# A change to a kernel

A Trainium2 kernel in raw Bass. Each change is traced through the code before it is run; then its result is given, and at the end why.

## The inputs

From the reference program:

~~~python
D_MODEL = 1024
BATCH = 1
SEQ = 512
DEPTH = 1
D_MIX = D_MODEL
ATT_WIDTH = D_MIX // 2
POOL_WIDTH = D_MIX - ATT_WIDTH
HEAD_DIM = 64
N_HEADS = ATT_WIDTH // HEAD_DIM
IDX_HEADS = 4
IDX_DIM = 64
IDX_ROPE_DIM = 32
INDEX_TOPK = 256
POOL_WINDOWS = (2, 4, 8, 16)
N_POOL_GROUPS = len(POOL_WINDOWS)
POOL_CH = POOL_WIDTH // N_POOL_GROUPS
D_FF = 2816
ROPE_THETA = 10000.0
NORM_EPS = 1e-6
Q_BLOCK = 128
IN_SPLITS = (ATT_WIDTH, ATT_WIDTH, ATT_WIDTH, IDX_HEADS * IDX_DIM, IDX_DIM, IDX_HEADS, POOL_WIDTH)
IN_COLS = sum(IN_SPLITS)
GRID_W = 64
CTX_LEN = 256
A_HEADS = 8
A_KV_HEADS = 2
A_GROUPS = A_HEADS // A_KV_HEADS
B_HEADS = 8
B_KV_HEADS = 2
B_GROUPS = B_HEADS // B_KV_HEADS
WINDOW = 128
BLOCK = 128
CONV_WIDTH = 3
LN_EPS = 1e-5
QK_EPS = 1e-6
N_MOD = 6
DEEPNORM_ALPHA = (2.0 * DEPTH) ** 0.25
DEEPNORM_BETA = (8.0 * DEPTH) ** -0.25
OFF_QA = 0
OFF_KA = OFF_QA + A_HEADS * HEAD_DIM
OFF_VA = OFF_KA + A_KV_HEADS * HEAD_DIM
OFF_QB = OFF_VA + A_KV_HEADS * HEAD_DIM
def setup_inputs(seed=0):
    out = dict(first_inputs(seed))
    for name, value in second_inputs(seed + 1).items():
        if name != "x":
            out[name + "_2"] = value
    return out
def setup_inputs(seed=0):
    import zlib
    import numpy as np
    out = dict(_drawn_inputs(seed))
    spreads = {}
    factors = {'ffn1_norm': 4.541,
     'mix_norm': 3.858,
     'q_norm': 8.0,
     'k_norm': 8.0,
     'ffn2_norm': 7.579,
     'ctx_2': 8.0,
     'c_ctx_2': 4.854,
     'b_mod_2': 6.121,
     'b_in_2': 8.0,
     'attn_sink_2': 8.0,
     'q_norm_g_2': 8.0,
     'k_norm_g_2': 8.0,
     'w_branch_a_2': 2.715,
     'w_branch_b_2': 3.194,
     'ln1_b_2': 2.873,
     'conv_b_2': 8.0,
     'ln2_b_2': 2.851}
    for name, (base, spread) in spreads.items():
        noise = np.random.default_rng([zlib.crc32(name.encode()), seed]).standard_normal(out[name].shape)
        drawn = base * np.exp(spread * noise) if base else spread * noise
        out[name] = jnp.asarray(drawn.astype(out[name].dtype))
    for name, factor in factors.items():
        out[name] = (out[name] * factor).astype(out[name].dtype)
    return out
~~~

## The kernel

This version passes the check below. Parts that the changes do not touch are left out, as marked.

~~~python
from contextlib import ExitStack
import numpy as np
import concourse.bass as bass
from concourse import mybir
F32 = mybir.dt.float32
F32R = mybir.dt.float32r
I32 = mybir.dt.int32
ALU = mybir.AluOpType
ACT = mybir.ActivationFunctionType
AX_X = mybir.AxisListType.X
P = 128
D = 1024
S = 512
KT = D // P
ST = S // P
FF = 2816
NF = FF // P
CTX = 256
CT = CTX // P
HS = S // 2
DH = 64
NH = 8
ATT = NH * DH
NKV = 2
IDX_HEADS, IDX_DIM, IDX_ROT = 4, 64, 32
# ... lines 26 to 48 left out
N_CONST = _at
# ... lines 50 to 62 left out
    before = np.where(col >= row, np.float32(0), neg)
    after = np.where(col <= row, np.float32(0), neg)
# ... lines 65 to 111 left out
def _build(nc, t, stack):
    stages = []
    def stage(name, slabs, width, sources):
        base = sum(s["slabs"] for s in stages)
# ... lines 116 to 130 left out
    def rows(name, w, first, width, per):
# ... lines 132 to 148 left out
    lower, upper = slice(0, DH), slice(DH, P)
# ... lines 150 to 164 left out
    def sb(name, cols, dt=F32):
        return stack.enter_context(nc.sbuf_tensor(name, [P, cols], dt))
# ... lines 167 to 172 left out
        base, size = first_byte[room]
# ... lines 174 to 192 left out
    const = at("const", ("const", 0), N_CONST)
# ... lines 194 to 210 left out
    sink = sb("sink", 2 * NH)
    kHA = at("kHA", ("kv", 0), NKV * (CTX + S), F32R)
    kHB = at("kHB", ("kv", 1536), NKV * (CTX + S), F32R)
    kLA = at("kLA", ("free", 8320 - NKV * (CTX + S)), NKV * (CTX + S), F32R)
    kLB = at("kLB", ("rope", 0), NKV * (CTX + S), F32R)
# ... lines 216 to 221 left out
    stat = sb("stat", 4 * 32)
# ... lines 223 to 229 left out
    ident = cv("ident")
# ... lines 231 to 265 left out
    prob2B += [at(f"prob2B{n + 4}", ("free", 8320 - NKV * (CTX + S) + n * S), S) for n in range(3)]
# ... lines 267 to 269 left out
    total2B += [at(f"total2B{n + 2}", ("const", CONST["causal"][0] + n * S), S) for n in range(2)]
    shifted_q = [at(f"shifted_q{n}", ("stats", n * S), S, F32R) for n in range(3)]
    shifted_q += [at("shifted_q3", ("free", ST * 1536), S, F32R)]
    qB0 = at("qB0", ("raw", 3 * SLAB), NH * P, F32R)
    qA1 = at("qA1", ("raw", 2 * SLAB), NH * P, F32R)
# ... lines 275 to 281 stand in the diff
    tC = at("tC", ("free", ST * 1536 + 1536), 640)
    gates = at("gates", ("hid", 0), 16 * S)
    qA = at("qA", ("act", 0), NH * S, F32R)
    qB = at("qB", ("act", NH * S), NH * S, F32R)
    qA0 = at("qA0", ("const", CONST["cos1"][0]), NH * P, F32R)
# ... lines 287 to 300 left out
    ps = stack.enter_context(nc.psum_tensor("ps", [P, 8, 512], F32))
# ... lines 302 to 312 left out
    cleared = sem("cleared")
    hi_ready = sem("hi_ready")
    lo_ready = sem("lo_ready")
# ... lines 316 to 343 left out
    att_qk, q2_rot, q2_T, q2_hi, q2_lo, k2_hi = (sem(n) for n in ("att_qk", "q2_rot", "q2_T", "q2_hi", "q2_lo", "k2_hi"))
    logit, probs, prob_T, probT_a, probT_v, pv, attn_out = (sem(n) for n in (
        "logit", "probs", "prob_T", "probT_a", "probT_v", "pv", "attn_out"))
    lg_done, lg_max, shift_ready, shift_T, shift_row = (sem(n) for n in (
        "lg_done", "lg_max", "shift_ready", "shift_T", "shift_row"))
    q_copied, sink_diag, tables2 = sem("q_copied"), sem("sink_diag"), sem("tables2")
# ... lines 350 to 353 left out
    sink_sum, sink_exp = sem("sink_sum"), sem("sink_exp")
    low_zero = sem("low_zero")
# ... lines 356 to 367 left out
    def units1():
        for tile in range(ST):
            for head in range(NH):
                w = P * (tile + 1)
                half = (slice(0, DH), slice(DH, P))[head % 2]
                yield dict(W=w, bank=head % 4,
                           product=(qT1[half, (tile % 2 * 4 + head // 2) * P:][:, 0:P],
# ... lines 375 to 379 left out
    TILES2 = 2 * ST
    def wide(T):
        return T >= ST
# ... lines 383 to 387 left out
        return None if wide(T) or b not in (T + 1, T + 3) or b < CT else (T + 1, T + 3).index(b)
    STEPS2 = [(T, s) for T in range(TILES2) for s in range(len(key_blocks(T)))]
    STEP_OF = {ts: i for i, ts in enumerate(STEPS2)}
    def last_step(T):
        return len(key_blocks(T)) - 1
    ROOM0 = (0, 0, 0, 1, 0, 1, 0, 1)
    def room_of(n):
        T, head = divmod(n, NH)
        context, band = head // 4 * (CTX + S), cv("band")
        near, odd = context + CTX + (T - 1) * P, n % 2
        if wide(T):
            return odd * 1024, [(context, 512), (context + 512, 256)], None
        if T == 0:
            return ROOM0[head] * 512, [(near + P, 256), (context, 256)], band[:, P:5 * P]
        if T == ST - 1:
            return odd * 1024, [(context, 256), (near, 256)], band[:, 3 * P:7 * P]
# ... lines 404 to 419 stand in the diff
        return TURN_PARTS.index((n, branch)) + 1
# ... lines 421 to 442 stand in the diff
    MOD_FIRST = {("f1", 2): 4, ("f2", 0): 7, ("f2", 1): 11}
    CTX_SUMS = {("f1_down0", 1, 0): 0, ("f1_up1", 0, 0): 1, ("f1_up1", 2, 0): 2, ("f1_down1", 0, 1): 3}
    ACT_BEFORE = {"f1": 0, "f2": 2 * KT, "f3": 5 * KT}
    SILU_BEFORE = {f"f{a}_up{n}": NF * (a - 1) + f0 for a in (1, 2) for n, (f0, _) in enumerate(PARTS)}
# ... lines 447 to 462 left out
    GROUPS1 = len(group1) // NH
# ... lines 464 to 472 left out
    flat = ps[:].rearrange("p b n -> p (b n)")
# ... lines 474 to 482 left out
        if T in QUERY_HOME:
# ... lines 484 to 500 left out
    def turned(n, branch):
        what, h, q = TURNS2[n]
        own, other = (lower, upper) if branch == 0 else (upper, lower)
# ... lines 504 to 550 left out
    def _(sp):
# ... lines 552 to 559 left out
        def slab(st, i, j, first=False):
            if not first:
                sp.wait_ge(lo_ready, (i * 4 + (st["base"] + j - 3)) * 2)
            if st["name"] == "merge" and isinstance(i, int) and i == 0 and j >= 2:
                sp.wait_ge(total_done, ST)
                if j == 3:
                    sp.wait_ge(turned_qk, 2 * STEP_OF[ST, last_step(ST)] + 2)
            if st["name"] == "merge" and i == 1 and j == 0:
                sp.wait_ge(turned_qk, 2 * STEP_OF[ST + 1, last_step(ST + 1)] + 2)
# ... lines 569 to 582 left out
        for st in stages:
            begun = 0
            if st["name"] == "f1_up0":
# ... lines 586 to 588 left out
                sp.wait_ge(cleared, 1)
# ... lines 590 to 598 left out
            if st["name"] == "f2_up2":
                sp.wait_ge(mod_cols, 12)
                sp.dma_start(bias2[:], t["b_in_2"][0:1, 0:1536].broadcast_to([P, 1536])).then_inc(bias_in, 16)
            if st["name"] == "f3_up1":
                sp.wait_ge(slab_done, stage_of["f3_up0"]["base"])
                sp.dma_start(ln2_gB[:], t["ln2_g_2"].broadcast_to([P, D])).then_inc(gb_in, 16)
                sp.dma_start(ln2_bB[:], t["ln2_b_2"].broadcast_to([P, D])).then_inc(gb_in, 16)
# ... lines 606 to 612 left out
    @block.gpsimd
    def _(pool):
        nc.gpsimd.memset(vec_rows[:], 0.0).then_inc(cleared, 1)
# ... lines 616 to 621 stand in the diff
            for j in slots:
                a, w = j * SLAB, st["width"]
                for n, b in [(n, a + n * (w // 2)) for n in halves]:
                    pool.wait_ge(hi_ready, i * 8 + ((st["base"] + j) * 2 + n + 1))
                    nc.gpsimd.tensor_tensor(wL[:, b:b + w // 2], raw[:, b:b + w // 2], wH[:, b:b + w // 2].bitcast(F32),
                                            ALU.subtract).then_inc(lo_ready, 1)
# ... lines 628 to 631 left out
        G = nc.gpsimd
        def pooling(g):
# ... lines 634 to 645 left out
            head = pool_head[:, 0:w - 1]
# ... lines 647 to 650 left out
            G.tensor_copy(u[:, 0:w - 1], head).then_inc(pooled, 1)
            pool.wait_ge(pooled, g + 1)
        def key_turned(q):
            pool.wait_ge(qk_sq, q + 1)
            rotated(G, link, k1, 1, q, sq)
        def key_scaled(q):
            pool.wait_ge(k_scaled, 1)
            times_scale(G, k1, k_scale, q).then_inc(k_rot, 1)
        def zero_halves(buf, w, done):
            heads = buf[:].rearrange("p (a b s) -> p a b s", b=2, s=w)
            G.memset(heads[upper, :, 0, :], 0.0).then_inc(done, 1)
            G.memset(heads[lower, :, 1, :], 0.0).then_inc(done, 1)
            pool.wait_ge(done, 2)
        def normal_low(n):
            half, k = n // KT, n % KT
            pool.wait_ge(shifted, n + 1)
# ... lines 667 to 672 stand in the diff
            total, first = total2(T, kv), 1 if wide(T) else 0
            pool.wait_ge(prob_ready, 2 * STEP_OF[T, e] + kv + 1)
            if e > first:
                pool.wait_ge(added_p, added_to(T, e - 1, kv))
            elif not wide(T):
                pool.wait_ge(sink_diag, 2 * T + kv + 1)
            elif T >= ST + 2:
                pool.wait_ge(total_done, T - 1)
            before = prob2(T, 0, kv) if wide(T) and e == first else total
            G.tensor_tensor(total[:], before[:], prob2(T, e, kv)[:], ALU.add).then_inc(added_p, 1)
        def attended_low(what, n):
            pool.wait_ge(attn_high, highs_to(what, n))
            G.tensor_tensor(attended(attnL, what, n), attended(attnT, what, n), attended(actH, what, n).bitcast(F32),
                            ALU.subtract).then_inc(attn_low, 1)
        for st in stages:
# ... lines 688 to 693 left out
            elif st["name"] == "v":
# ... lines 695 to 701 left out
                for q in (2, 3):
                    key_turned(q)
                    key_scaled(q)
                    rotated(G, link, q1, 0, q, sq)
                    times_scale(G, q1, q_scale, q).then_inc(q_rot, 1)
            else:
                if st["name"] == "merge":
                    pool.wait_ge(q2_rot, 1)
# ... lines 710 to 715 stand in the diff
                    zero_halves(qiT, S, qi_zero)
                begun = 0
# ... lines 718 to 731 stand in the diff
                    begun = 1
                if st["name"] == "f3_up0":
                    lows(st, 0, slots=(0, 1))
# ... lines 735 to 749 left out
    def _(pe):
        def product(out, a, b, first, last):
            return nc.tensor.matmul(out, a, b, start=first, stop=last)
# ... lines 753 to 766 left out
        def feature_tiles(name, opH, opL, ready, K=KT, drained=drained_v, after=None, late=None, peel=0, during=None, tail=None,
                          first=None, paired=False):
            st = stage_of[name]
            def body(i, js=range(SLOTS)):
                for j in js:
                    pe.wait_ge(drained, i * 4 + (drain_base[name] + j - 3))
                    for k in range(K):
                        if k in (0, K // 2):
                            pe.wait_ge(lo_ready, i * 8 + ((st["base"] + j) * 2 + (1 if k == 0 else 2)))
# ... lines 776 to 802 left out
        def slab_pair(name, ready, K, after=None):
            st, d0 = stage_of[name], drain_base[name]
            for ks in (range(K - 1), (K - 1,)):
                for j in range(2):
                    for k in ks:
                        if k == 0:
                            pe.wait_ge(lo_ready, (st["base"] + j + 1) * 2)
# ... lines 810 to 819 left out
        def token_tiles(name, width, bank0, before, after=None, tiles=None, inside=None, bank_free=None):
            st = stage_of[name]
            before()
            for j in range(SLOTS):
                for kk in range(2):
                    k, a = 2 * j + kk, j * SLAB + kk * width
                    pe.wait_ge(lo_ready, (st["base"] + j) * 2 + kk + 1)
# ... lines 827 to 853 left out
        nc.tensor.transpose(bank(1, KT), vec_rows[0:KT, 0:P], ident[0:KT, 0:KT]).then_inc(gain_T, 1)
# ... lines 855 to 1070 left out
        def idx_score(n):
            q, head = n // IDX_HEADS + 1, n % IDX_HEADS
# ... lines 1073 to 1082 left out
        for j in range(SLOTS):
            pe.wait_ge(lo_ready, (st["base"] + j + 1) * 2)
# ... lines 1085 to 1114 left out
        def tile_turn(q):
            if q:
                pe.wait_ge(qk_out, 2 * q)
            if q > 1:
                pe.wait_ge(attn_out, q - 1)
# ... lines 1120 to 1133 left out
        def during1(n):
# ... lines 1135 to 1139 left out
            if n in EARLY_TURN:
                if EARLY_TURN[n] == 0:
                    pe.wait_ge(hid_ready, NF + 4)
                    pe.wait_ge(attn_out, GROUPS1 - 1)
# ... lines 1144 to 1153 left out
        def logit_pair(n):
# ... lines 1155 to 1158 left out
            for u in group1[n:n + 2]:
                q, keys = u["product"]
                product(bank(u["bank"], u["W"]), q, keys, True, True).then_inc(att_qk, 1)
# ... lines 1162 to 1173 left out
        def first_attention():
            def values(n):
                u = group1[n]
                g, head = n // NH, n % NH
                pe.wait_ge(probT_a, n + 1)
                if n == 0:
                    pe.wait_ge(drained_a, drain_base["v"] + 4)
                if V_TURNS[n + 1] > 0:
                    pe.wait_ge(probT_v, V_TURNS[n + 1])
                if head == 0 and g >= 2:
                    pe.wait_ge(attn_out, g - 1)
                for b, v in enumerate(u["v"]):
                    mm = product(bank(6 + g % 2, DH, head * DH), probT1[:, (n % 2) * 768 + b * P:][:, 0:P], v,
                                 b == 0, b == len(u["v"]) - 1)
                mm.then_inc(pv, 1)
            for n in range(len(group1)):
# ... lines 1190 to 1192 left out
                if n > 0:
                    values(n - 1)
                during1(n)
            values(len(group1) - 1)
# ... lines 1197 to 1202 stand in the diff
            elif n == NH + 1:
                pe.wait_ge(drained_a, drain_base["gates"] + 16)
            elif n in (1, 2, NH):
                pe.wait_ge(lg_max, n)
            else:
                pe.wait_ge(lg_max, n - 1)
            if n in TURNED_FOR:
                pe.wait_ge(q2_lo, TURNED_FOR[n])
            at_col, pieces, _ = room_of(n)
            own = queries(T, head // 4)[:, head % 4, :]
            for key, w in pieces:
                out = flat[:, at_col:at_col + w]
                if wide(T):
# ... lines 1216 to 1247 stand in the diff
            out, m = four_heads(bank(4 + kv)), mask_block(T, e)
            product(out, kH[:, a:a + P], queries(T, kv), True, False)
            mm = product(bank(4 + kv), kL[rows, a:a + P], shifted_q[T % 2 * 2 + kv][rows, :], False, m is None)
            if m is not None:
                mm = product(out, maskR[:, m * P:(m + 1) * P], identR[:].unsqueeze(1).broadcast_to([P, 4, P]), False, True)
            mm.then_inc(turned_qk, 1)
        def step_values(T, e):
            v, b = (vB if wide(T) else vA), key_blocks(T)[e]
            pe.wait_ge(prob_ready, 2 * STEP_OF[T, e] + 2)
            if e == 0 and T == 0:
                pe.wait_ge(q2_lo, parts_to(6, 1))
            elif e == 0:
# ... lines 1260 to 1264 left out
        def totals_spread(T):
            if wide(T):
                pe.wait_ge(added_v, 2 * (T - ST) + 2)
            else:
                pe.wait_ge(added_p, added_to(T, last_step(T), 1))
            if T == 0:
                pe.wait_ge(q2_lo, parts_to(9, 1))
            else:
                pe.wait_ge(attn_out, GROUPS1 + T)
            for kv, half in enumerate((lower, upper)):
                mm = product(ps[half, 6, :], unit[:], total2(T, kv)[:], True, True)
            mm.then_inc(total_done, 1)
        def second_attention():
            for T, e in STEPS2:
# ... lines 1279 to 1285 left out
                elif T > 0:
                    shift_rows(T, 1)
                    for before in LAST_VALUES[last_step(T - 1) + 1]:
                        step_values(T - 1, before)
                turned_logits(T, e, 1)
                for n in soon[:1] if e == 0 else ():
                    logits2(n)
                for n in soon[1:2]:
                    logits2(n)
                if e > 0:
                    if T > 0 and e == TOTAL_AT[T]:
                        totals_spread(T - 1)
                    for before in VALUES_AT[last_step(T) + 1].get(e, ()):
                        step_values(T, before)
                if (T, e) in TURN_AT:
# ... lines 1301 to 1308 stand in the diff
            for k in ks:
                if j == 0 and k < 4:
                    pe.wait_ge(hid_ready, NF + 4 + k + 1)
# ... lines 1312 to 1315 left out
        def first_out1():
            base = stage_of["out1"]["base"]
            pe.wait_ge(logit, len(group1))
            pe.wait_ge(lo_ready, (base + 1) * 2)
            out1_part(0, range(4, KT))
            pe.wait_ge(attn_out, GROUPS1)
            for k in range(4):
                attn1_turn(k, (ST - 1,)).then_inc(at_T, 1)
            pe.wait_ge(lo_ready, (base + 4) * 2)
# ... lines 1325 to 1339 left out
        def turn2(n):
            what, h, q = TURNS2[n]
            before = [m for m in range(n) if TURN_BANK[m] == TURN_BANK[n]]
            if before:
                pe.wait_ge(q2_lo, parts_to(before[-1], 1))
# ... lines 1345 to 1351 stand in the diff
                src = [nat[:, m * 1536 + (NH + h) * P:] for m in range(ST)]
            else:
                src = [kctx[:, (m % 2 * NKV + m // 2) * P:] for m in range(4)]
            for m in range(4):
                mm = nc.tensor.transpose(bank(TURN_BANK[n], P, m * P), src[m][:, 0:P], ident)
            mm.then_inc(q2_T, 1)
        def first_turns(j, k):
            if (j, k) == (0, 1):
                pe.wait_ge(drained_v, drain_base["merge"])
                pe.wait_ge(q2_rot, 1)
# ... lines 1362 to 1369 stand in the diff
        def merge_part(j, ks):
            pe.wait_ge(lo_ready, (merge_base + j + 1) * 2)
            for k in ks:
                if j == 0:
                    pe.wait_ge(attn_low, len(HIGHS) if k >= 4 else highs_to("tile", 3))
                a = j * SLAB + k * P
                mm = split_product(bank(j + 4 * (k // 4)), wH[:, a:a + P], wL[:, a:a + P],
                                   actH[:, k * S:(k + 1) * S], attnL[:, k * S:(k + 1) * S], k % 4 == 0, k % 4 == 3)
            return mm
# ... lines 1379 to 1388 stand in the diff
        for j in range(SLOTS):
            pe.wait_ge(lo_ready, (merge_base + 4 + j + 1) * 2)
            pe.wait_ge(drained_v, drain_base["merge"] + j + 1)
# ... lines 1392 to 1423 left out
    def _(act):
        chain = Chain(act, a_step)
        link = chain.link
        act.dma_start(ident, t["const"][:, 0:P]).then_inc(const_in, 16)
        act.wait_ge(cleared, 1)
# ... lines 1429 to 1436 left out
        def split(st, i, j):
# ... lines 1438 to 1443 left out
            for b in (a, a + w // 2):
                nc.scalar.activation(wH[:, b:b + w // 2], raw[:, b:b + w // 2], ACT.Copy).then_inc(hi_ready, 1)
# ... lines 1446 to 1465 left out
        nc.scalar.activation(gain0[:], bank(1, KT), ACT.Copy).then_inc(gain_ready, 1)
        act.wait_ge(gain_ready, 1)
        def half_of_first_slab(half, landed):
            act.wait_ge(landed, 16)
            nc.scalar.activation(wH[:, half * 512:half * 512 + 512], raw[:, half * 512:half * 512 + 512],
                                 ACT.Copy).then_inc(hi_ready, 1)
        for k in range(KT):
            act.wait_ge(xT, k + 1)
            nc.scalar.activation(tile(actH, k), bank(X_BANK[k]), ACT.Copy, scale=gain0[:, k:k + 1]).then_inc(act_hi, 1)
# ... lines 1475 to 1486 left out
        act.dma_start(const[:, P:], t["const"][:, P:]).then_inc(tables_in, 16)
        for dst, src in ((gain1[:, 0:DH], t["q_norm"]), (gain1[:, DH:], t["k_norm"]),
# ... lines 1489 to 1491 left out
            act.dma_start(dst, src.broadcast_to([P, src.shape[1]])).then_inc(misc_in, 16)
# ... lines 1493 to 1503 left out
        def silu(name):
            def drain(i, j):
# ... lines 1506 to 1508 left out
                else:
                    f = i * 2 + j // 2
                    act.wait_ge(h_ready, f + (SILU_BEFORE[name] + 1))
                    nc.scalar.activation(tile(hidH, f), h[:], ACT.Copy).then_inc(h_high, 1)
            return drain
        def normed(name, gain, acc0):
            def drain(i, j):
                m = i * 4 + j
                act.wait_ge(drained_v, i * 4 + (drain_base[name] + j + 1))
                nc.scalar.activation(tile(actH, m), tile(x, m), ACT.Copy, scale=col(gain, m)).then_inc(act_hi, 1)
# ... lines 1519 to 1535 left out
        def token_stage(name, bank0, into, width, wait=None, first=None, order=range(ST)):
# ... lines 1537 to 1546 left out
            for q in order:
                if name == "v":
                    act.wait_ge(v_block, q + 1)
                nc.scalar.activation(into[:, q * width:(q + 1) * width], bank(bank0 + q, width), ACT.Copy,
                                     scale=rn[:, q:q + 1]).then_inc(drained_a, ST // len(order))
# ... lines 1552 to 1570 left out
        for j in range(SLOTS):
# ... lines 1572 to 1574 left out
            nc.scalar.activation(tile(u_pool, j), bank(j), ACT.Copy).then_inc(drained_a, 1)
            split(stage_of["k"], 0, j)
            if j == 1:
                act.wait_ge(idx_T, 1)
                for half in (lower, upper):
                    nc.scalar.activation(kiT[half, :], ps[0:DH, 6, :], ACT.Copy).then_inc(idx_keys, 1)
# ... lines 1581 to 1585 left out
        def tile_columns(q):
            into = (qT1[:, q % 2 * 4 * P:][:, 0:4 * P].rearrange("p (a s) -> p a s", a=4),
                    kT1[:].rearrange("p (a s) -> p a s", a=4)[:, :, q * P:(q + 1) * P])
            for n, b in enumerate(TURN1_BANK[q]):
                act.wait_ge(qk_T, 2 * q + n + 1)
                nc.scalar.activation(into[n], bank(b).rearrange("p (a s) -> p a s", a=4), ACT.Copy).then_inc(qk_out, 1)
        def pool_high(g):
            act.wait_ge(pool_mm, g + 1)
            nc.scalar.activation(tile(hidH, 4 + g), bank(POOL_BANK[g]), ACT.Copy,
                                 scale=col("pool_scale", g)).then_inc(pool_hi, 1)
# ... lines 1596 to 1602 left out
        def exps(n):
# ... lines 1604 to 1606 left out
            nc.scalar.activation(p, p, ACT.Exp, scale=-1.0, bias=stat[:, c:c + 1],
                                 accum_out=stat[:, 32 + c:33 + c]).then_inc(probs, 1)
# ... lines 1609 to 1614 left out
        def first_attention():
            def copy(n):
# ... lines 1617 to 1620 left out
                nc.scalar.activation(probT1[:, (n % 2) * 768:][:, 0:w], bank(4, w), ACT.Copy).then_inc(probT_a, 1)
# ... lines 1622 to 1627 left out
        for k in range(4):
            act.wait_ge(at_T, k + 1)
            nc.scalar.activation(tile(hidH, k), bank(AT1_BANK[k]), ACT.Copy).then_inc(at_hi, 1)
# ... lines 1631 to 1643 left out
        def gate(i, j):
            act.wait_ge(slab_done, i * 4 + (stage_of["gates"]["base"] + j + 1))
            nc.scalar.activation(tile(gates, i * 4 + j), bank(j), ACT.Sigmoid,
                                 bias=col("b_gate", i * 4 + j)).then_inc(drained_a, 1)
        def turned_high(n, branch):
            act.wait_ge(q2_T, n + 1)
            src, high, _, copy = turned(n, branch)
            nc.scalar.activation(high, src, ACT.Copy).then_inc(q2_hi, 1)
            if copy is not None:
# ... lines 1653 to 1683 stand in the diff
                act.wait_ge(turned_qk, 2 * STEP_OF[T - 2, last_step(T - 2)] + kv + 1)
            act.wait_ge(q2_hi, parts_to(2 * T + 3 + kv, 0) if 0 < T < ST else parts_to(2 + kv, 0) if T == 0 else len(TURN_PARTS))
            nc.scalar.activation(four_heads(shifted_q[T % 2 * 2 + kv][rows, :]), queries(T, kv)[rows], ACT.Copy).then_inc(q_copied, 1)
        def sink_term(T, kv):
            a = 64 + T % 2 * NH + 4 * kv
            act.wait_ge(sink_sum, 2 * T + kv + 1)
            nc.scalar.activation(stat[:, a:a + 4], stat[:, a:a + 4], ACT.Exp).then_inc(sink_exp, 1)
# ... lines 1691 to 1693 left out
            for m in range(4):
                ins = nc.scalar.activation(total2(T, kv)[:, m * P:(m + 1) * P], ident, ACT.Copy, scale=stat[:, a + m:a + m + 1])
            ins.then_inc(sink_diag, 1)
        def values_copied(T):
            act.wait_ge(step_pv, STEP_OF[T, last_step(T)] + 1)
            nc.scalar.activation(result(attnT, T), four_heads(bank(7)), ACT.Copy).then_inc(values_out, 1)
        def attended_high(what, n):
            act.wait_ge(attn_out, GROUPS1 + (ST if what == "tile" else n + 1))
            nc.scalar.activation(attended(actH, what, n), attended(attnT, what, n), ACT.Copy).then_inc(attn_high, 1)
        def turned_probs(T, e, kv):
            i = STEP_OF[T, e]
            act.wait_ge(turned_qk, 2 * i + kv + 1)
            if e + STEP_OF[T, 0] - STEP_OF[T // ST * ST, 0] >= 4:
                t, b = STEPS2[i - 4]
                act.wait_ge(step_pv, i - 3)
                if b == last_step(t) and wide(t):
                    act.wait_ge(added_v, 2 * (t - ST) + kv + 1)
                else:
                    act.wait_ge(added_p, added_to(t, max(b, 1) if wide(t) else b, kv))
            nc.scalar.activation(prob2(T, e, kv)[:], bank(4 + kv), ACT.Exp, scale=DH ** -0.5).then_inc(prob_ready, 1)
        def second_attention():
            for T, e in STEPS2:
# ... lines 1716 to 1721 stand in the diff
                    for branch in range(2):
# ... lines 1723 to 1736 stand in the diff
        slabs("gates", 0, gate, last=last_gates)
        second_attention()
        values_copied(TILES2 - 1)
        attended_high(*HIGHS[-1])
# ... lines 1741 to 1743 left out
        slabs("merge", 0, nothing)
# ... lines 1745 to 1848 left out
    def _(dve):
        chain = Chain(dve, v_step)
        link = chain.link
        V = nc.vector
# ... lines 1853 to 2081 left out
        for head in range(IDX_HEADS):
            half = (lower, upper)[head % 2]
            V.tensor_copy(qiT[half, head * S + P:(head + 1) * S], ps[half, 4 + head // 2, P:S]).then_inc(idx_cols, 1)
        def mask_of(q):
            return work[:, P * (q * (q + 1) // 2 - 1):][:, 0:P * (q + 1)]
        for n in range((ST - 1) * IDX_HEADS):
            q, head = n // IDX_HEADS + 1, n % IDX_HEADS
# ... lines 2089 to 2138 left out
        def masked(n, src):
# ... lines 2140 to 2143 left out
            V.tensor_tensor_reduce(out=prob_of(n)[:, 0:u["W"]], in0=src, in1=u["mask"],
                                   scale=-(DH ** -0.5), scalar=3e38, op0=ALU.add, op1=ALU.min,
                                   accum_out=stat[:, c:c + 1]).then_inc(logit, 1)
        def first_attention():
# ... lines 2148 to 2157 left out
            def normalise(g):
# ... lines 2159 to 2163 left out
                V.tensor_tensor(u["out"].rearrange("p (h d) -> p h d", h=NH),
                                bank(6 + g % 2).rearrange("p (h d) -> p h d", h=NH),
                                inverse.unsqueeze(2).broadcast_to([P, NH, DH]), ALU.mult).then_inc(attn_out, 1)
# ... lines 2167 to 2176 left out
            normalise(GROUPS1 - 1)
        def maximum(n):
            T, head = divmod(n, NH)
            at_col, pieces, mask = room_of(n)
# ... lines 2181 to 2214 stand in the diff
            dve.wait_ge(added_p, added_to(T, e - 1, kv))
            V.tensor_tensor(total[:], total[:], prob2(T, e, kv)[:], ALU.add).then_inc(added_v, 1)
        def normalise2(T):
            into, sums = result(attnT, T), four_heads(bank(6))
            dve.wait_ge(total_done, T + 1)
            V.reciprocal(sums, sums).then_inc(inverted, 1)
            dve.wait_ge(inverted, T + 1)
# ... lines 2222 to 2238 stand in the diff
                    shift_spread(T, 1)
                if e == last_step(T) and T + 1 < TILES2:
                    shift_spread(T + 1, 0)
                if (T, e) in LOWS_BEFORE:
                    for branch in range(2):
                        turned_low(LOWS_BEFORE[T, e], branch)
                if e == 0 and wide(T - 1):
                    for kv in range(NKV):
# ... lines 2247 to 2253 stand in the diff
                        turned_low(LOWS_AFTER[T, e], branch)
            for kv in range(NKV):
                last_add(TILES2 - 1, kv)
            normalise2(TILES2 - 1)
# ... lines 2258 to 2264 left out
        for n, (f0, nf) in enumerate(PARTS):
# ... lines 2266 to 2314 left out
        dve.wait_ge(drained_v, drain_base["merge"])
# ... lines 2316 to 2333 left out
        def turned_low(n, branch):
            src, high, low, copy = turned(n, branch)
            dve.wait_ge(q2_hi, parts_to(n, branch))
            if copy is not None:
                dve.wait_ge(k2_hi, KEYS_TO[parts_to(n, branch) - 1])
            V.tensor_tensor(low, src, high.bitcast(F32), ALU.subtract).then_inc(q2_lo, 1)
# ... lines 2340 to 2342 left out
        def merge(i):
            for j in range(SLOTS):
                m = i * 4 + j
                dve.wait_ge(slab_done, i * 4 + (stage_of["merge"]["base"] + j + 1))
                link(V.tensor_tensor(mA[:], bank(j), tile(gates, m), ALU.mult))
                V.tensor_tensor(mB[:], bank(4 + j), tile(gates, m + 8), ALU.mult).then_inc(drained_v, 1)
                dve.wait_ge(drained_v, i * 4 + (drain_base["merge"] + j + 1))
# ... lines 2350 to 2378 left out
        base, acc0 = 3 * KT, ACC_TOTAL[2]
# ... lines 2380 to 2610 left out
def kernel(**inputs):
# ... lines 2612 to 2620 left out
    t["const"] = nc.dram_tensor("in_const", (P, N_CONST), F32, kind="ExternalInput").ap()
# ... lines 2622 to 2625 left out
~~~

## The check

Each version is built for the chip and then run in the instruction-level simulator with its race detector on. The run must end, and the outputs must be finite and agree with the reference within bounds. A version can fail by a data race, a semaphore race, a deadlock, NaN or inf, wrong values, a read of memory that it has not written, or a refusal by the build. The simulator fills memory that was never written with NaN and refuses most reads of bytes that still belong to an earlier tile.

## Change 1, to the kernel above

~~~diff
--- before.py
+++ after.py
@@ -275,7 +275,7 @@
     qB1 = at("qB1", ("raw", 0), NH * P, F32R)
     identR = at("identR", ("const", CONST["causal"][0]), P, F32R)
     maskR = at("maskR", ("const", CONST["sin2"][0]), 2 * P, F32R)
-    neg_max = sb("neg_max", 2 * NH, F32R)
+    neg_max = sb("neg_max", 20, F32R)
     unit = sb("unit", DH)
     nat = at("nat", ("free", 0), ST * 1536)
     bias2 = at("bias2", ("free", ST * 1536), 1536)
@@ -404,16 +404,18 @@
         return odd * 1024 + P, [(near, 384), (context, 256)], band[:, 0:5 * P]
     def shift_col(T, kv):
         return (4 + kv) * 512 if T == 0 else 6 * 512 + kv * P
+    def maxima_of(T, kv):
+        return neg_max[:, 10 * (T % 2) + 5 * kv:][:, 0:5]
     def four(T):
-        return slice(0, 4) if wide(T) else slice(DH, DH + 4)
+        return slice(0, 5) if wide(T) else slice(DH, DH + 5)
     TURNS2 = ([("c", 0, 0), ("k", 0, 0), ("q", 0, 0), ("q", 1, 0), ("k", 1, 0)]
               + [("q", h, q) for q in range(1, ST) for h in range(2)])
     TURN_BANK = [4, 5, 6, 7, 4, 6, 7] + 4 * [6]
-    TURN_AT = {(0, 0): 7, (0, 1): 8, (1, 0): 9, (1, 2): 10}
+    TURN_AT = {(0, 0): 7, (0, 1): 8, (1, 0): 9, (1, 4): 10}
     EARLY_PARTS = ([(0, 0), (1, 0), (2, 0), (3, 0), (0, 1), (1, 1), (2, 1), (3, 1)]
                    + [(n, branch) for n in range(4, 7) for branch in range(2)])
-    LOWS_BEFORE = {(1, 3): 10}
-    LOWS_AFTER = {(0, 0): 7, (0, 1): 8, (1, 0): 9}
+    LOWS_BEFORE = {(0, 1): 7, (0, 2): 8}
+    LOWS_AFTER = {(1, 0): 9, (1, 4): 10}
     TURN_PARTS = EARLY_PARTS + [(n, branch) for n in range(7, len(TURNS2)) for branch in range(2)]
     KEYS_TO = [sum(TURNS2[n][0] != "q" for n, _ in TURN_PARTS[:e + 1]) for e in range(len(TURN_PARTS))]
     def parts_to(n, branch):
@@ -421,22 +423,26 @@
     TURNED_FOR = {0: parts_to(2, 0), 4: parts_to(4, 0), NH: parts_to(5, 0), NH + 4: parts_to(6, 0),
                   2 * NH: parts_to(7, 0), 2 * NH + 4: parts_to(8, 0), 3 * NH: parts_to(9, 0), 3 * NH + 4: parts_to(10, 0),
                   4 * NH: len(TURN_PARTS)}
-    EARLY_TURNS = {(0, 1): (0, 1, 2, 3), (1, 1): (4,), (1, 6): (5,), (2, 5): (6,)}
-    EARLY_LOGITS = {(1, 3): 0, (1, 5): 1, (1, 7): 2, (2, 1): 3, (2, 3): 4, (2, 4): 5, (2, 6): 6, (2, 7): 7, (3, 7): NH}
-    EARLY_ROWS = {(3, 1): 0, (3, 5): 1}
-    AHEAD = ([[1, 2], [3, 4], [5, 6], [7]], [[], [0, 1, 2], [3, 4, 5], [6], [7]], [[0], [1, 2, 3], [4, 5], [6], [7]],
-             [[0], [1, 2, 3], [4, 5], [6, 7, 8]], [[1], [2, 3], [4], [5, 6], [7], [8]], [[1], [2, 3], [4], [5, 6], [7], [8]],
-             [[1], [2, 3], [4], [5, 6], [7], []], 6 * [[]])
+    EARLY_TURNS = {(0, 1): (0, 1, 2, 3), (1, 0): (4,), (2, 4): (5,), (2, 6): (6,)}
+    EARLY_LOGITS = {(1, 3): (0,), (1, 7): (1,), (2, 1): (2,), (2, 3): (3,), (2, 5): (4,), (2, 6): (5, 6), (2, 7): (7,), (3, 3): (NH,)}
+    EARLY_ROWS = {(3, 1): 0, (3, 6): 1}
+    AHEAD = ([[1, 2], [3, 4], [5, 6], [7]], [[0], [1, 2, 3], [], [4, 5], [6, 7]], [[0, 1], [2, 3], [4], [5, 6], [7]],
+             [[0, 1], [2, 3], [4, 5], [6, 7, 8]], [[1], [2, 3], [4], [5], [6], [7, 8]], [[1], [2, 3], [4], [5], [6], [7, 8]],
+             [[1], [2, 3], [4, 5], [6], [7], []], 6 * [[]])
+    ROUNDED_AT = {(0, 1): 0, (0, 3): 1, (1, 1): 0, (1, 4): 1, (2, 2): 0, (2, 4): 1, (3, 2): 0, (4, 3): 0, (5, 3): 0, (6, 3): 0, (6, 4): 1}
     VALUES_AT = {4: {2: (0, 1)}, 5: {2: (0, 1)}, 6: {2: (0, 1), 4: (2, 3)}}
     LAST_VALUES = {4: (2, 3), 5: (2, 3, 4), 6: (4, 5)}
-    TOTAL_AT = (0, 1, 1, 2, 2, 2, 2, 2)
+    TOTAL_AT = (0, 1, 1, 1, 2, 2, 2, 2)
+    INVERSE_AT = (0, 2, 1, 1, 2, 2, 2, 2)
     def ahead(T, s):
         return [(T + 1) * NH + head for head in AHEAD[T][s]]
-    HIGHS_AT = {(4, 3): ("tile", 0), (4, 4): ("tile", 1), (4, 5): ("tile", 2), (5, 1): ("tile", 3),
-                (5, 3): ("late", 4), (6, 3): ("late", 5), (7, 3): ("late", 6)}
-    HIGHS = list(HIGHS_AT.values()) + [("late", 7)]
-    SPLIT_AT = {(5, 4): 2, (6, 4): 3}
-    LOWS_AT = {(6, 4): 2, (7, 1): 3}
+    HIGHS_AT = {(4, 3): (("tile", 0),), (4, 4): (("tile", 1), ("tile", 2)), (5, 3): (("tile", 3),), (5, 4): (("late", 4),),
+                (6, 4): (("late", 5),), (7, 3): (("late", 6),)}
+    FINE_AT = {(4, 3): (("tile", 0),), (4, 4): (("tile", 1), ("tile", 2)), (5, 3): (("tile", 3),), (6, 0): (("late", 4),),
+               (7, 0): (("late", 5),), (7, 5): (("late", 6),)}
+    HIGHS = [piece for some in HIGHS_AT.values() for piece in some] + [("late", 7)]
+    SPLIT_AT = {(5, 3): 2, (6, 2): 3}
+    LOWS_AT = {(6, 0): 2, (6, 4): 3}
     def highs_to(what, n):
         return HIGHS.index((what, n)) + 1
     ACC_TOTAL = [KT, 2 * KT, 3 * KT, 5 * KT, 6 * KT]
@@ -616,6 +622,7 @@
         nc.gpsimd.memset(ones[:], 1.0 / D).then_inc(cleared, 1)
         nc.gpsimd.memset(zero[:], 0.0).then_inc(cleared, 1)
         nc.gpsimd.memset(unit[:], 1.0).then_inc(cleared, 1)
+        nc.gpsimd.memset(neg_max[:].bitcast(F32), 0.0).then_inc(cleared, 1)
         for g, w in enumerate(POOL_WINDOWS):
             nc.gpsimd.memset(inv_w[:, g:g + 1], 1.0 / w).then_inc(cleared, 1)
         def lows(st, i, then=None, slots=range(SLOTS), halves=(0, 1)):
@@ -667,6 +674,13 @@
             pool.wait_ge(act_hi, 4 * KT + n + 1)
             G.tensor_tensor(half_of(actL, k, half), aff[:, (n % 2) * HS:][:, 0:HS], half_of(actH, k, half).bitcast(F32),
                             ALU.subtract).then_inc(act_low, 1)
+        def sink_added(T, kv):
+            a = 64 + T % 2 * NH + 4 * kv
+            pool.wait_ge(shift_ready, 2 * T + kv + 1)
+            if T >= 2:
+                pool.wait_ge(sink_diag, 2 * (T - 2) + kv + 1)
+            G.tensor_tensor(stat[:, a:a + 4], maxima_of(T, kv)[:, 1:5].bitcast(F32), sink[:, 4 * kv:4 * kv + 4],
+                            ALU.add).then_inc(sink_sum, 1)
         def add_probs(T, e, kv):
             if not added_by_pool(T, e):
                 return
@@ -710,6 +724,8 @@
                     pool.wait_ge(lo_ready, (st["base"]) * 2)
                     G.memset(kLA[four(0), :].bitcast(F32), DH ** 0.5).then_inc(low_zero, 1)
                     pool.wait_ge(low_zero, 1)
+                    G.memset(kLA[DH:DH + 1, :].bitcast(F32), 0.0).then_inc(low_zero, 1)
+                    pool.wait_ge(low_zero, 2)
                 if st["name"] == "idx":
                     pool.wait_ge(slab_done, stage_of["ctxkv"]["base"])
                     pool.wait_ge(lo_ready, st["base"] * 2)
@@ -718,14 +734,20 @@
                 if st["name"] == "merge":
                     lows(st, 0, slots=(0, 1))
                     G.memset(kLB[lower, :].bitcast(F32), 0.0).then_inc(low_zero, 1)
-                    pool.wait_ge(low_zero, 2)
+                    pool.wait_ge(low_zero, 3)
                     G.memset(kLB[four(ST), :].bitcast(F32), DH ** 0.5).then_inc(low_zero, 1)
-                    pool.wait_ge(low_zero, 3)
+                    pool.wait_ge(low_zero, 4)
+                    for kv in range(NKV):
+                        sink_added(0, kv)
                     for T, e in STEPS2:
+                        if e == last_step(T) and T + 1 < ST:
+                            sink_added(T + 1, 0)
+                        if e == 0 and 0 < T < ST:
+                            sink_added(T, 1)
                         for kv in range(NKV):
                             add_probs(T, e, kv)
-                        if (T, e) in HIGHS_AT:
-                            attended_low(*HIGHS_AT[T, e])
+                        for piece in FINE_AT.get((T, e), ()):
+                            attended_low(*piece)
                         if (T, e) in LOWS_AT:
                             lows(st, 0, slots=(LOWS_AT[T, e],))
                     attended_low(*HIGHS[-1])
@@ -1197,6 +1219,7 @@
         def logits2(n):
             T, head = divmod(n, NH)
             if n == 0:
+                pe.wait_ge(low_zero, 2)
                 pe.wait_ge(drained_a, drain_base["gates"] + 13)
             elif n == 3:
                 pe.wait_ge(drained_a, drain_base["gates"] + 14)
@@ -1216,32 +1239,31 @@
                     mm = product(out, own, kHB[:, key:key + w], True, True)
                 else:
                     product(out, own, kHA[:, key:key + w], True, False)
-                    mm = product(out, own[lower], kLA[lower, key:key + w], False, True)
+                    mm = product(out, own[0:DH + 1], kLA[0:DH + 1, key:key + w], False, True)
                 at_col += w
             mm.then_inc(lg_done, 1)
         def shift_rows(T, kv):
             pe.wait_ge(shift_ready, 2 * T + kv + 1)
             if T == 0:
                 pe.wait_ge(q2_lo, parts_to((4, 1)[kv], 1))
-            elif T in (1, 2) and kv == 0:
-                pe.wait_ge(q2_lo, parts_to((8, 10)[T - 1], 1))
+            elif (T, kv) in ((1, 0), (2, 1)):
+                pe.wait_ge(q2_lo, parts_to((8, 10)[kv], 1))
             elif kv == 0:
                 pe.wait_ge(attn_out, GROUPS1 + T - 1)
             else:
                 pe.wait_ge(shift_row, 2 * T + 1)
-            a = T % 2 * NH + 4 * kv
-            nc.tensor.transpose(flat[0:4, shift_col(T, kv):][:, 0:P], neg_max[:, a:a + 4].bitcast(F32), ident).then_inc(shift_T, 1)
+            nc.tensor.transpose(flat[0:5, shift_col(T, kv):][:, 0:P], maxima_of(T, kv).bitcast(F32), ident).then_inc(shift_T, 1)
         def turned_logits(T, e, kv):
             i, a = STEP_OF[T, e], kv * (CTX + S) + key_blocks(T)[e] * P
-            kH, kL, rows = (kHB, kLB, slice(0, P)) if wide(T) else (kHA, kLA, slice(0, DH + 4))
+            kH, kL, rows = (kHB, kLB, slice(0, P)) if wide(T) else (kHA, kLA, slice(0, DH + 5))
             if i == 0:
                 pe.wait_ge(q2_lo, parts_to(4, 1))
-                pe.wait_ge(low_zero, 1)
+                pe.wait_ge(low_zero, 2)
                 pe.wait_ge(tables2, 3)
             else:
                 pe.wait_ge(prob_ready, 2 * i - 1 + kv)
             if (T, e) == (ST, 0):
-                pe.wait_ge(low_zero, 3)
+                pe.wait_ge(low_zero, 4)
             if e == 0:
                 pe.wait_ge(q_copied, 2 * T + kv + 1)
                 pe.wait_ge(shift_row, 2 * T + kv + 1)
@@ -1301,8 +1323,8 @@
                     turn2(TURN_AT[T, e])
                 for n in soon[2:]:
                     logits2(n)
-                if T == TILES2 - 1 and e in (1, 3):
-                    merge_part(e // 2, range(4))
+                if (T, e) == STEPS2[-1]:
+                    merge_part(0, range(4))
         token_tiles("v", ATT, 4, before_v, after=first_turn, inside=first_logits)
         first_attention()
         def out1_part(j, ks):
@@ -1345,7 +1367,7 @@
             if n == 9:
                 pe.wait_ge(shift_row, 4)
             if n == 10:
-                pe.wait_ge(attn_out, GROUPS1 + 1)
+                pe.wait_ge(shift_row, 5)
             if what == "q":
                 src = [nat[:, q * 1536 + (4 * h + m) * P:] for m in range(4)]
             elif what == "k":
@@ -1362,8 +1384,8 @@
                 pe.wait_ge(kctx_ready, 2)
             for n in EARLY_TURNS.get((j, k), ()):
                 turn2(n)
-            if (j, k) in EARLY_LOGITS:
-                logits2(EARLY_LOGITS[j, k])
+            for n in EARLY_LOGITS.get((j, k), ()):
+                logits2(n)
             if (j, k) in EARLY_ROWS:
                 shift_rows(0, EARLY_ROWS[j, k])
         merge_base = stage_of["merge"]["base"]
@@ -1379,10 +1401,11 @@
         pe.wait_ge(drained_v, drain_base["proj2"])
         feature_tiles("gates", actH, actL, (act_ready, 3 * KT), drained=drained_a, tail=first_turns)
         second_attention()
+        merge_part(1, range(4))
+        totals_spread(TILES2 - 1)
         for before in LAST_VALUES[last_step(TILES2 - 1) + 1]:
             step_values(TILES2 - 1, before)
         merge_part(2, range(4))
-        totals_spread(TILES2 - 1)
         merge_part(3, range(4))
         for j in range(SLOTS):
             merge_part(j, range(4, KT)).then_inc(slab_done, 1)
@@ -1653,31 +1676,38 @@
                 nc.scalar.activation(copy, src, ACT.Copy).then_inc(k2_hi, 1)
         def last_gates(i):
             merge = stage_of["merge"]
-            for piece in EARLY_PARTS[:5]:
+            for piece in EARLY_PARTS[:7]:
                 turned_high(*piece)
             gate(i, 0)
+            act.wait_ge(lo_ready, merge["base"] * 2)
+            for piece in EARLY_PARTS[7:9]:
+                turned_high(*piece)
+            queries_copied(0, 0)
+            queries_copied(0, 1)
+            gate(i, 1)
             split(merge, 0, 0)
-            for piece in EARLY_PARTS[5:6]:
-                turned_high(*piece)
-            act.wait_ge(lo_ready, merge["base"] * 2)
-            for piece in EARLY_PARTS[6:10]:
-                turned_high(*piece)
             nc.scalar.activation(exp_of_zero[:], zero[:], ACT.Exp).then_inc(exp_begun, 1)
-            turned_high(5, 0)
-            gate(i, 1)
-            act.wait_ge(lo_ready, (merge["base"] + 1) * 2)
-            turned_high(5, 1)
+            turned_high(*EARLY_PARTS[9])
             split(merge, 0, 1)
             nc.scalar.activation(identR[:], ident, ACT.Copy).then_inc(tables2, 1)
             for n, a in enumerate((0, 2 * P)):
                 nc.scalar.activation(maskR[:, n * P:(n + 1) * P], cv("band")[:, a:a + P], ACT.Copy).then_inc(tables2, 1)
-            turned_high(6, 0)
-            queries_copied(0, 0)
-            queries_copied(0, 1)
+            turned_high(*EARLY_PARTS[10])
+            act.wait_ge(lo_ready, (merge["base"] + 1) * 2)
+            for piece in EARLY_PARTS[11:]:
+                turned_high(*piece)
+            maxima_rounded(0, 0)
             gate(i, 2)
-            turned_high(6, 1)
             sink_term(0, 0)
+            maxima_rounded(0, 1)
             sink_term(0, 1)
+        def maxima_rounded(T, kv):
+            act.wait_ge(lg_max, T * NH + 4 * kv + 4)
+            if T >= 2:
+                act.wait_ge(shift_T, 2 * (T - 2) + kv + 1)
+            a = T % 2 * NH + 4 * kv
+            nc.scalar.activation(maxima_of(T, kv)[:, 1:5], stat[:, a:a + 4], ACT.Copy,
+                                 scale=-(DH ** -0.5) if wide(T) else 1.0).then_inc(shift_ready, 1)
         def queries_copied(T, kv):
             rows = upper if wide(T) else lower
             if T >= 2:
@@ -1716,6 +1746,8 @@
                 if (T, e) == (0, 0):
                     act.wait_ge(slab_done, stage_of["merge"]["base"])
                     nc.scalar.activation(tile(gates, 15), bank(3), ACT.Identity, bias=col("b_gate", 15)).then_inc(drained_a, 1)
+                if e == 0 and T > ST - 1 and (T - 1, last_step(T - 1) - 1) not in ROUNDED_AT:
+                    maxima_rounded(T, 1)
                 for kv in range(NKV):
                     turned_probs(T, e, kv)
                 if (T, e) in TURN_AT:
@@ -1723,14 +1755,16 @@
                         turned_high(TURN_AT[T, e], branch)
                 if e in (1, 2) and T + 1 < TILES2:
                     queries_copied(T + 1, e - 1)
+                if (T, e) in ROUNDED_AT:
+                    maxima_rounded(T + 1, ROUNDED_AT[T, e])
                 if e == last_step(T) and T + 1 < ST:
                     sink_term(T + 1, 0)
                 if e == 0 and 0 < T < ST:
                     sink_term(T, 1)
                 if e == 0 and T > 0:
                     values_copied(T - 1)
-                if (T, e) in HIGHS_AT:
-                    attended_high(*HIGHS_AT[T, e])
+                for piece in HIGHS_AT.get((T, e), ()):
+                    attended_high(*piece)
                 if (T, e) in SPLIT_AT:
                     split(stage_of["merge"], 0, SPLIT_AT[T, e])
         nc.scalar.activation(exp_of_zero[:], zero[:], ACT.Sigmoid).then_inc(table_ready, 1)
@@ -2181,34 +2215,21 @@
             room = flat[:, at_col:at_col + sum(w for _, w in pieces)]
             into = stat[:, n % 16:n % 16 + 1]
             dve.wait_ge(lg_done, n + 1)
+            if T >= 2 and head % 4 == 0:
+                dve.wait_ge(shift_ready, 2 * (T - 2) + head // 4 + 1)
             if wide(T):
                 V.tensor_reduce(into, room, AX_X, ALU.max).then_inc(lg_max, 1)
             else:
                 V.tensor_tensor_reduce(out=room, in0=room, in1=mask, scale=-(DH ** -0.5), scalar=sink[:, NH + head:][:, 0:1],
                                        op0=ALU.add, op1=ALU.min, accum_out=into).then_inc(lg_max, 1)
-            if head % 4 == 3:
-                shift(T, head // 4)
-        def shift(T, kv):
-            a = T % 2 * NH + 4 * kv
-            dve.wait_ge(lg_max, T * NH + 4 * kv + 4)
-            if T >= 2:
-                dve.wait_ge(shift_T, 2 * (T - 2) + kv + 1)
-            V.tensor_scalar(neg_max[:, a:a + 4], stat[:, a:a + 4], -(DH ** -0.5) if wide(T) else 1.0, None,
-                            ALU.mult).then_inc(shift_ready, 1)
-            if not wide(T):
-                dve.wait_ge(shift_ready, 2 * T + kv + 1)
-                if T >= 2:
-                    dve.wait_ge(sink_diag, 2 * (T - 2) + kv + 1)
-                V.tensor_tensor(stat[:, 64 + a:64 + a + 4], neg_max[:, a:a + 4].bitcast(F32), sink[:, 4 * kv:4 * kv + 4],
-                                ALU.add).then_inc(sink_sum, 1)
         def shift_spread(T, kv):
             rows, c = four(T), shift_col(T, kv)
             dve.wait_ge(shift_T, 2 * T + kv + 1)
             if T >= 2:
                 dve.wait_ge(turned_qk, 2 * STEP_OF[T - 2, last_step(T - 2)] + kv + 1)
             V.tensor_tensor(four_heads(shifted_q[T % 2 * 2 + kv][rows, :]),
-                            flat[0:4, c:c + P].unsqueeze(1).broadcast_to([4, 4, P]),
-                            const[0:4, 0:4].unsqueeze(2).broadcast_to([4, 4, P]), ALU.mult).then_inc(shift_row, 1)
+                            flat[0:5, c:c + P].unsqueeze(1).broadcast_to([5, 4, P]),
+                            const[0:5, 1:5].unsqueeze(2).broadcast_to([5, 4, P]), ALU.mult).then_inc(shift_row, 1)
         def last_add(T, kv):
             e, total = last_step(T), total2(T, kv)
             dve.wait_ge(prob_ready, 2 * STEP_OF[T, e] + kv + 1)
@@ -2222,17 +2243,18 @@
             dve.wait_ge(values_out, T + 1)
             V.tensor_tensor(into, into, sums, ALU.mult).then_inc(attn_out, 1)
         def before_second():
-            for n, pieces in enumerate((EARLY_PARTS[:6], EARLY_PARTS[6:7], EARLY_PARTS[7:9], EARLY_PARTS[9:10],
-                                        EARLY_PARTS[10:11], (), EARLY_PARTS[11:12])):
+            for n, pieces in enumerate((EARLY_PARTS[:5], EARLY_PARTS[5:7], (), EARLY_PARTS[7:9], EARLY_PARTS[9:10], (),
+                                        EARLY_PARTS[10:11])):
                 for piece in pieces:
                     turned_low(*piece)
                 maximum(n)
+            turned_low(*EARLY_PARTS[11])
             shift_spread(0, 0)
             maximum(NH - 1)
-            shift_spread(0, 1)
+            maximum(NH)
             for piece in EARLY_PARTS[12:]:
                 turned_low(*piece)
-            maximum(NH)
+            shift_spread(0, 1)
         def second_attention():
             for T, e in STEPS2:
                 if e == 0 and T > 0:
@@ -2247,7 +2269,7 @@
                         last_add(T - 1, kv)
                 for n in ahead(T, e):
                     maximum(n)
-                if T > 0 and e == TOTAL_AT[T]:
+                if T > 0 and e == INVERSE_AT[T]:
                     normalise2(T - 1)
                 if (T, e) in LOWS_AFTER:
                     for branch in range(2):
~~~

### Trace

1. Hunks in order.
 - `neg_max` grows from 16 to 20 columns. `maxima_of` gives five columns per (T, kv), and `four(T)` becomes five rows.
 - The schedule tables change: TURN_AT, LOWS_*, EARLY_*, AHEAD, TOTAL_AT, HIGHS_AT, SPLIT_AT. ROUNDED_AT, INVERSE_AT and FINE_AT are new.
 - Pool: a zero memset of `neg_max`; a new `sink_added` (stat 64.., `sink_sum`); a memset of row 64 of `kLA`, so `low_zero` now runs to 4; calls in the merge loop.
 - PE: `low_zero` waits 2 and 4; `kLA[0:DH + 1]`; `shift_rows` transposes five columns; `merge_part` and `totals_spread` move.
 - ACT: `last_gates` reordered; a new `maxima_rounded` (`shift_ready`), called there and in `second_attention`.
 - DVE: `shift` removed; `maximum` waits on `shift_ready`; `shift_spread` on five rows; `before_second` reordered.

2. The five rows. `maxima_of(T, kv)` starts at 10·(T%2)+5·kv: 0, 5, 10, 15, each 5 wide, so 20 columns fit. Column 0 of each comes from `nc.gpsimd.memset(neg_max[:].bitcast(F32), 0.0)` and columns 1:5 from ACT. The transpose puts a zero in row 0 and the maxima in rows 1 to 4. `const[0:5, 1:5]` is ident columns 1 to 4, so row r keeps head r−1 and row 0 becomes zero. For a narrow T, row 64 of `shifted_q` is 0 against `kLA` row 64, also 0. For a wide T, row 0 is 0 against 8. The values are right.

3. Does the K=65 product add junk? `own[0:DH + 1]` brings partition 64 of the query buffer against `kLA[DH:DH + 1]`, memset to 0.0 as the second `low_zero` increment. PE waits `low_zero, 2` before logit 0. The query row is in the same buffer that the first product reads in full as `own`, so it is written. The later waits of 3 (Pool) and 4 (Pool, PE at (ST,0)) match increments three and four. Closed.

4. Does Pool's read in `sink_added` race with ACT rewriting the same columns for T+2? `maxima_rounded(2, 0)` is placed at ACT step (1,1). ACT has passed `sink_term(0, 0)` by then, which waited `sink_sum` 1, Pool's completed read. For (4,0) at step (3,2), `sink_term(2, 0)` ran at (1, last). Closed. DVE reuse of `stat[:, n % 16]` is held by `dve.wait_ge(shift_ready, 2 * (T - 2) + head // 4 + 1)`.

5. The opening in `last_gates`. `maxima_rounded(0, 0)` waits `lg_max` 4. DVE reaches `maximum(3)` after EARLY_PARTS[7:9], whose highs ACT issued before. Logit 3 is at (2,3) and needs drained gates+14, given by `gate(i, 1)`, earlier on ACT. Then `gate(i, 2)`, and `sink_term(0, 0)` needs Pool's `sink_added(0, 0)`, behind lows of slots 0 and 1, which ACT has split. `maxima_rounded(0, 1)` needs `lg_max` 8: `maximum(7)` sits behind `shift_spread(0, 0)`, fed by the row turn at (3,1), and logit 7 is issued at (2,7). `shift_rows(0, 1)` comes at (3,6), after slab 2, so no circle appears among the printed lines.

6. The rounding that replaced `shift`. The removed code ran on DVE after every fourth head, sixteen times for TILES2 = 8. All replacement calls: two in `last_gates`, the ROUNDED_AT entries (eleven), and the guard `if e == 0 and T > ST - 1 and (T - 1, last_step(T - 1) - 1) not in ROUNDED_AT: maxima_rounded(T, 1)`. Step counts follow from AHEAD's rows (one per step) and `room_of`: 4, 5, 5, 4, then 6 per wide tile; T=3 uses two context and two near blocks, 512 columns. So `last_step(3)` = 3.

7. ROUNDED_AT by hand: (0,1)→(1,0), (0,3)→(1,1), (1,1)→(2,0), (1,4)→(2,1), (2,2)→(3,0), (2,4)→(3,1), (3,2)→(4,0), (4,3)→(5,0), (5,3)→(6,0), (6,3)→(7,0), (6,4)→(7,1). Missing are (4,1), (5,1), (6,1), left to the guard.
 - T=4: key (3, 3−1) = (3,2). It is in ROUNDED_AT, with value 0. The guard is false and nothing is called.
 - T=5: key (4,4), absent, so (5,1) is called.
 - T=6: key (5,4), absent, so (6,1) is called.
 - T=7: key (6,4), present with value 1, so the skip is right.
 The calls total 2+11+2 = 15, against 16 needed. Tile 4, kv 1 is never rounded.

8. Could another call supply it? `maxima_rounded` is a new name, so unprinted unchanged lines cannot call it, and no other added line increments `shift_ready`. The ACT loop's only sites are those two.

9. The consequence. After step (3,2) `shift_ready` is 2·4+1 = 9. PE at T=4, e=0 runs `shift_rows(4, 1)`: `pe.wait_ge(shift_ready, 2 * T + kv + 1)` = 10. That call is under `elif T > 0`, before `turned_logits(T, e, 1)`. The next increment is `maxima_rounded(5, 0)` at ACT step (4,3). ACT first has `turned_probs(4, 0, 1)`: i = 4+5+5+4 = 18, `act.wait_ge(turned_qk, 2 * i + kv + 1)` = 38. The 38th increment is PE's `turned_logits(4, 0, 1)`, which stands behind `shift_rows(4, 1)` and also waits `shift_row` 10. DVE's `shift_spread(4, 1)` waits `shift_T` 10 from the same PE transpose. So PE waits for ACT and ACT for PE. The Trainium skill's PSUM page gives ScalarE's queue as strict FIFO, so ACT cannot reach (4,3) early.

10. Does something break before step 18? The heads needed are ready: (1,1) at (0,3) needs head 7 of AHEAD[0][3]; (2,0) at (1,1) needs heads 0 to 3 by AHEAD[1][1]; (3,0) at (2,2) needs head 3 by (2,1); (4,0) at (3,2) likewise by (3,1). Turn 10 at (1,4) waits `shift_row` 5, which `shift_spread(2, 0)` gives at DVE (1,4), before `turned_low(10)` in LOWS_AFTER; `shift_rows(2, 1)` then waits that low. `normalise2(0)` at (1,2) precedes `shift_rows(2, 0)`, which waits GROUPS1+1. No earlier circle and no unordered access shows. The caller of `shift_rows(T+1, 0)` is in left-out lines.

11. Legality: the new ACT copy reads SBUF and writes F32R in SBUF; Pool's `sink_added` touches only SBUF, so the rule that GPSIMD cannot reach PSUM holds. The five-row operands start at 0 or 64. No refusal appears.

12. Weighing. The missing rounding of (4,1) holds on every schedule: a membership test finds (3,2), which was entered for kv 0. Forecast: the run stops at the first wide tile, with PE waiting for `shift_ready` 10, ACT for `turned_qk` 38 and DVE for `shift_T` 10. It is a deadlock.

Verdict before the run: it deadlocks (chance of passing: 3 in 100).

### Result

The version failed with a data race.

~~~text
RaceCondition: Single-core race (core 0)
WRITE(qB0_137) without proper synchronization with prior op READ(raw_53) which is Pool instruction #484, but this WRITE is only synchronized with Pool instructions through #478.
Prior Instruction I-2371 :  PL TensorTensor wait:S[hi_ready]>=R[Pool_tmp_2368] out=[dt.float32r@wL_55_set+3072:[[4096, 128], [1, 512]]] in=[dt.float32@raw_53_set+3072:[[4096, 128], [1, 512]], dt.float32@wH_54_set+3072:[[4096, 128], [1, 512]]] op=AluOpType.subtract  update:S[lo_ready]++1
Current Instruction I-12598 : ACT Activation wait:S[q2_T]>=3 out=[dt.float32r@qB0_137_set+65536:[[1024, 64], [1, 512]]] in=[dt.float32@ps_set+265216:[[4096, 64], [1, 512]], 0, 1, 0] func=ActivationFunctionType.Copy  update:S[q2_hi]++1
~~~

## Trying a fix

ACT writes partitions 64 and up of `qB0`, behind `q2_T` 3: part (2, 1), since it is the high of turn 2. `qB0` lies at `raw` column 3·SLAB = 3072, which Pool's subtraction #484 still reads; ACT's knowledge of Pool ends at #478. In EARLY_PARTS that part has index 6. The old `last_gates` issued `[6:10]` after `lo_ready` reached `merge["base"] * 2`, the count that closes the gate slabs' lows. The changed line `EARLY_PARTS[:7]` puts it before that wait. A repair must restore the order; moving only index 6 behind the existing wait keeps the new schedule. Step 7 also found a deadlock, repaired here too: the guard must skip only entries whose value is 1, so that (4, 1) is rounded.

~~~diff
--- before.py
+++ after.py
@@ -1677,9 +1677,9 @@
         def last_gates(i):
             merge = stage_of["merge"]
-            for piece in EARLY_PARTS[:7]:
+            for piece in EARLY_PARTS[:6]:
                 turned_high(*piece)
             gate(i, 0)
             act.wait_ge(lo_ready, merge["base"] * 2)
-            for piece in EARLY_PARTS[7:9]:
+            for piece in EARLY_PARTS[6:9]:
                 turned_high(*piece)
             queries_copied(0, 0)
@@ -1747,5 +1747,5 @@
                     act.wait_ge(slab_done, stage_of["merge"]["base"])
                     nc.scalar.activation(tile(gates, 15), bank(3), ACT.Identity, bias=col("b_gate", 15)).then_inc(drained_a, 1)
-                if e == 0 and T > ST - 1 and (T - 1, last_step(T - 1) - 1) not in ROUNDED_AT:
+                if e == 0 and T > ST - 1 and ROUNDED_AT.get((T - 1, last_step(T - 1) - 1)) != 1:
                     maxima_rounded(T, 1)
                 for kv in range(NKV):
~~~

Part 6 now follows every gate low. `gate(i, 0)` needs only slab 0, and turn 4 needs `q2_lo` 5, so the later part closes no circle. The guard now calls (4, 1), (5, 1) and (6, 1), giving sixteen roundings; `lg_max` 40 comes from step (3, 3), before tile 4. The remaining risk is another fault behind the first, such as the earlier `queries_copied` writing the `stats` room, whose former users are left out. Chance of passing: 62 in 100.

The patched version passed the check.

The pass confirms that `[:6]` with `[6:9]` orders piece (2, 1) after Pool's reads. It cures the race and gives up only that piece's start ahead of `gate(i, 0)`. The guard edit supplies the sixteenth rounding by the count, but no run tested it alone and the hang was never observed, so that hunk's need rests on the code. The risk named for the `stats` room was a guess at left-out lines; no fault showed there. The patched version was not run on a chip.

## Why change 1 failed

Bytes that one engine still reads may be reused under another name only after an order on that read. Here `raw` and `wH` feed the subtractions of Pool's `lows`, which write `wL`, and a wait for enough of its `lo_ready` increments gives that order. `EARLY_TURNS` issues turn 2 at (0, 1), where PE's printed `lo_ready` wait for k = 0 covers only the first half of slot 0. With two subtracts per slot, slot 3's first half comes six later, which likely explains how far ACT's knowledge of Pool reached. Before the change `EARLY_PARTS[6:10]` stood after the wait for every low before merge.

A chip can be harmed: the Trainium skill's architecture overview calls unsynchronised access to the same memory a real hazard, and Pool could subtract from query values. Not run.

The second fault has its own rule: each tile and kv needs one `shift_ready` increment, so a guard that skips a call by looking in the table must test that the table's entry is for that kv, not merely that an entry exists.

The trace in hindsight. Step 5 opened `last_gates` but followed only semaphore counts and never asked which bytes each moved piece writes. It assumed that moving pieces across `act.wait_ge(lo_ready, merge["base"] * 2)` was free. Step 10's "no unordered access shows" is therefore false. The `qB0` line places that name in `raw`, and the removed `for piece in EARLY_PARTS[6:10]:` stood after that wait.

The deadlock of steps 7 to 9 is a second fault, later than this write. The recount of 15 calls for 16 needs holds, and the patched version calls `maxima_rounded(T, 1)` for T = 4, 5 and 6. Only the hang itself was not run. Step 12 ranked it first because the earlier race was missed, so its forecast that the run would end in a deadlock was wrong.

To carry over. When an instruction moves across a semaphore wait, list the bytes it writes, including overlaid names, and check that the wait it left was not what ordered another engine's last read of those bytes.
